# A change to a kernel

A Trainium2 kernel in raw Bass. Each change is traced through the code before it is run; then its result is given, and at the end why.

## The inputs

From the reference program:

~~~python
D_MODEL = 1024
BATCH = 1
SEQ = 1024
DEPTH = 1
DEC_BATCH = 8
DEC_SEQ = 8
PAST_LEN = 256
PAGE_SIZE = 128
N_MEM = 256
A_HEADS = 4
A_QK_DIM = 64
A_V_DIM = 128
A_WIDTH = A_HEADS * A_V_DIM
G_HEADS = 4
G_K_DIM = 64
G_V_DIM = 128
G_WIDTH = G_HEADS * G_V_DIM
G_GATE_RANK = 16
G_GATE_TAU = 16.0
M_HEADS = 4
M_DIM = 128
M_WIDTH = M_HEADS * M_DIM
BRANCH_WIDTH = 512
N_BRANCH = 3
Q_BLOCK = 128
GLA_CHUNK = 64
EPS = 1e-6
IN_SIZES = (A_HEADS * 2 * A_QK_DIM, A_HEADS * 2 * A_QK_DIM, A_WIDTH, A_WIDTH,
            G_HEADS * G_K_DIM, G_HEADS * G_K_DIM, G_WIDTH, G_WIDTH, G_GATE_RANK,
            M_WIDTH, M_WIDTH, N_BRANCH * D_MODEL)
IN_COLS = sum(IN_SIZES)
kernel_name = "hybrid_diffattn_gla_memory_decode_step"
_drawn_inputs = setup_inputs
def setup_inputs(seed: int = 0) -> dict:
    key = jax.random.key(seed)
    ks = jax.random.split(key, 32)
    f32 = jnp.float32
    n_pages = PAST_LEN // PAGE_SIZE
    used = DEC_BATCH * n_pages
    n_pool = used + max(1, used // 4)
    nrm = lambda k, shape, s: jax.random.normal(k, shape, f32) * s
    gain = lambda k, shape: 1.0 + 0.02 * jax.random.normal(k, shape, f32)
    page_table = jax.random.permutation(ks[0], n_pool)[:used].reshape(DEC_BATCH, n_pages).astype(jnp.int32)
    return {
        "x_prompt": nrm(ks[1], (BATCH, SEQ, D_MODEL), 1.0),
        "x_sample": nrm(ks[2], (DEC_BATCH, DEC_SEQ, D_MODEL), 1.0),
        "cache_k_a": nrm(ks[3], (DEPTH, n_pool, PAGE_SIZE, A_HEADS, 2 * A_QK_DIM), 1.0),
        "cache_v_a": nrm(ks[4], (DEPTH, n_pool, PAGE_SIZE, A_HEADS, A_V_DIM), 1.0),
        "page_table": page_table,
        "state_gla": nrm(ks[5], (DEPTH, DEC_BATCH, G_HEADS, G_K_DIM, G_V_DIM), 0.3),
        "cache_mem_k": nrm(ks[6], (DEPTH, DEC_BATCH, N_MEM, M_HEADS, M_DIM), 1.0),
        "cache_mem_v": nrm(ks[7], (DEPTH, DEC_BATCH, N_MEM, M_HEADS, M_DIM), 1.0),
        "mem_prompt": nrm(ks[8], (BATCH, N_MEM, D_MODEL), 1.0),
        "norm_x": gain(ks[9], (DEPTH, D_MODEL)),
        "w_in": nrm(ks[10], (DEPTH, D_MODEL, IN_COLS), D_MODEL ** -0.5),
        "g_qa": gain(ks[11], (DEPTH, A_QK_DIM)),
        "g_ka": gain(ks[12], (DEPTH, A_QK_DIM)),
        "lam": nrm(ks[13], (DEPTH, 4, A_QK_DIM), 0.1),
        "g_oa": gain(ks[14], (DEPTH, A_V_DIM)),
        "w_a2": nrm(ks[15], (DEPTH, G_GATE_RANK, G_HEADS * G_K_DIM), G_GATE_RANK ** -0.5),
        "b_a": nrm(ks[16], (DEPTH, G_HEADS * G_K_DIM), 0.1),
        "g_ob": gain(ks[17], (DEPTH, G_V_DIM)),
        "g_qm": gain(ks[18], (DEPTH, M_DIM)),
        "g_km": gain(ks[19], (DEPTH, M_DIM)),
        "norm_mem": gain(ks[20], (DEPTH, D_MODEL)),
        "w_mkv": nrm(ks[21], (DEPTH, D_MODEL, 2 * M_WIDTH), D_MODEL ** -0.5),
        "w_branch": nrm(ks[22], (DEPTH, N_BRANCH, BRANCH_WIDTH, D_MODEL), BRANCH_WIDTH ** -0.5),
        "w_o": nrm(ks[23], (DEPTH, D_MODEL, D_MODEL), D_MODEL ** -0.5),
    }
def setup_inputs(seed=0):
    import zlib
    import numpy as np
    out = dict(_drawn_inputs(seed))
    spreads = {}
    factors = {'g_qa': 8.0,
     'g_ka': 3.108,
     'lam': 8.0,
     'g_oa': 8.0,
     'g_ob': 8.0,
     'g_qm': 8.0,
     'g_km': 2.905,
     'norm_mem': 2.928}
    for name, (base, spread) in spreads.items():
        noise = np.random.default_rng([zlib.crc32(name.encode()), seed]).standard_normal(out[name].shape)
        drawn = base * np.exp(spread * noise) if base else spread * noise
        out[name] = __import__('jax').numpy.asarray(drawn.astype(out[name].dtype))
    for name, factor in factors.items():
        out[name] = (out[name] * factor).astype(out[name].dtype)
    return out
~~~

## The kernel

This version passes the check below. Parts that the changes do not touch are left out, as marked.

~~~python
import math
from contextlib import ExitStack
import numpy as np
import concourse.bass as bass
from concourse import mybir
F32 = mybir.dt.float32
F32R = mybir.dt.float32r
I32 = mybir.dt.int32
ALU = mybir.AluOpType
ACT = mybir.ActivationFunctionType
AX = mybir.AxisListType
P = 128
D = 1024
KD = D // P
NP_TOK, NS_TOK = 1024, 64
T = NP_TOK + NS_TOK
NMEM = 256
H = 4
W = 512
KW = W // P
NB = 8
# ... lines 22 to 29 left out
C_AQ, C_AK, C_AV, C_AZ = 0, 512, 1024, 1536
C_GQ, C_GK, C_GV, C_GZ, C_GR = 2048, 2304, 2560, 3072, 3584
C_MQ, C_MZ, C_GL = 3600, 4112, 4624
PT = NP_TOK // P
CH = [(0, 364), (364, 364), (728, 360)]
CHW = 364
def shape_tables():
# ... lines 37 to 67 left out
    keep[:, 0:NP_TOK:GC] = 0
    keep[:, NP_TOK::QB] = 0
# ... lines 70 to 72 left out
def heavy_jobs():
    jobs, stage = [], {}
    def add(name, some):
# ... lines 76 to 82 stand in the diff
    add("V", [("rows", "gv", r) for r in range(PT + 1)])
    add("Z", [("cols", "gz", f, c) for f in range(KW) for c in range(3)])
    pairs = lambda br: [(k, br, f, c) for f in range(KD) for c in range(3) for k in ("gate", "up")]
    add("PA", pairs(0))
    add("MZ", [("cols", "mz", f, c) for f in range(KW) for c in range(3)])
    add("Q", [("rows", "mq", r) for r in range(PT + 1)])
    add("PB", pairs(1))
# ... lines 90 to 92 left out
JOBS, STAGE = heavy_jobs()
NORMED = {"mk": 128, "q": 64, "k": 64, "mq": 128}
NJ = [n for n, j in enumerate(JOBS) if j[0] == "rows" and j[1] in NORMED]
KJ = [n for n in NJ if JOBS[n][1] in ("k", "mk")]
ZJ = [n for n, j in enumerate(JOBS) if j[0] == "gate" or (j[0] == "cols" and j[1] in ("az", "gz", "mz"))]
def ring_loads():
    first, last = {}, {}
# ... lines 100 to 107 left out
        last[key] = n
    return [(key, last[key]) for key in first]
LOADS = ring_loads()
LOAD_OF = {key: i for i, (key, _) in enumerate(LOADS)}
STEPS_A = H * PT + NB
# ... lines 113 to 119 stand in the diff
    return [(g, min(g + 4, nb)) for g in range(0, nb, 4)]
def transposed_uses():
    uses = [("norm", n) for n in NJ if n in STAGE["X"]]
    for u in range(1, STEPS_A + 1):
        if u <= H * PT:
            uses += [("a", u - 1, g) for g, _ in groups_A(u - 1)]
# ... lines 126 to 137 left out
TRN = transposed_uses()
# ... lines 139 to 141 left out
ROWS_TILE = lambda r: P if r < PT else NS_TOK
def parts_before(seq, n):
    return sum(1 for x in seq if x < n)
def hybrid_step(nc, x_prompt, x_sample, cache_k, cache_v, page_table, state_gla, mem_k, mem_v,
# ... lines 146 to 152 left out
    def sem(name):
        return ctx.enter_context(nc.semaphore(name))
    xs = x_sample.rearrange("b q d -> (b q) d")
    NMT = NMEM // P
    TILES = [(mem_prompt[0, t * P:(t + 1) * P, :], P) for t in range(NMT)] + \
            [(x_prompt[0, t * P:(t + 1) * P, :], P) for t in range(PT)] + [(xs, NS_TOK)]
    NT = len(TILES)
    with ctx:
        arena_base = -(-nc.sbuf_base // 32) * 32
        arena = sb("arena", [P, 51928])
# ... lines 163 to 168 left out
        def at(off, shape):
            return shaped(arena[:, off:off + int(np.prod(shape))], shape)
        def part(name, off, shape):
            n = int(np.prod(shape))
            t = nc.alloc_sbuf_tensor_at(name, [P, n], F32R, offset=arena_base + 4 * off)
            return shaped(t[:, 0:n], shape)
        def pairs_of(name, places, width):
            return [part(f"{name}{i}_{x}", o + 2 * width * x, [2, width])
                    for i, (o, n) in enumerate(places) for x in range(n)]
# ... lines 178 to 184 stand in the diff
        alibi = at(26368, [H, NP_TOK])
        gqT, gkT = at(30720, [2, T]), at(30720 + 2176, [2, T])
        mqT, mzT = at(30720, [H, T]), at(17408, [KW, T])
        gv = at(17408, [9, W])
# ... lines 189 to 198 stand in the diff
        NSK = PAST + NS_TOK
        kpage = [at(SCR + 1024 * i, [NPG, W]) for i in range(2)]
        vpage = [at(SCR + 2048 + 1024 * i, [NPG, W]) for i in range(2)]
        Ps = [at(SCR + 4096 + 320 * i, [NSK]) for i in range(2)]
        WIN = NS_TOK - QB + NS_TOK * H
        aTs = at(SCR + 4736, [3, WIN])
        otok = at(SCR, [W])
# ... lines 206 to 223 left out
        w_mq = at(SCR + 4352, [KD, W])
        Pm = at(SCR + 4352, [H, NMEM])
        PmT = at(SCR + 5376, [8, P])
        qpadM = at(SCR + 6400, [H, NB, 32])
        kpageM = [at(30720 + 1024 * i, [2, W]) for i in range(2)]
        vpageM = [at(30720 + 2048 + 1024 * i, [2, W]) for i in range(2)]
        PsM = at(30720 + 4096, [NMEM])
# ... lines 231 to 239 stand in the diff
        wg_hi = [[part(f"wg_hi{i}_{x}", o + step * x, [KD // 2, P]) for x in range(2)]
                 for i, (o, step) in enumerate(((35072 + 1536, 2048), (SCR + 7424, 512)))]
        wg_lo = [part(f"wg_lo{i}", 35072 + 2048 * i, [KD, P]) for i in range(2)]
        wu_lo = [part(f"wu_lo{i}", 35072 + 2048 * i + 1024, [KW, P]) for i in range(2)]
        wu_hi = [part(f"wu_hi{i}", 39168 + 512 * i, [KW, P]) for i in range(2)]
        wo_hi, wo_lo = pairs_of("wo_hi", [(0, 4)], D), pairs_of("wo_lo", [(22016, 4)], D)
        m_hi = [part(f"m_hi{i}", 17408 + 1024 * i, [KD, P]) for i in range(2)]
# ... lines 247 to 272 left out
        sc_all = ctx.enter_context(nc.psum_tensor("scores", [P, 4, W], F32))
        HV = [ctx.enter_context(nc.psum_tensor(f"heavy{i}", [P, W], F32)) for i in range(2)]
        TR = ctx.enter_context(nc.psum_tensor("transposed", [P, W], F32))
        OB = ctx.enter_context(nc.psum_tensor("attended", [P, W], F32))
        tmp = [at(TAIL + 728 + 512 + CHW * i, [CHW]) for i in range(2)]
        hv_full = [sem("hv_full0"), sem("hv_full1")]
        hv_free = [sem("hv_free0"), sem("hv_free1")]
        ring_in = [sem("ring_in0"), sem("ring_in1")]
        tm_w = [sem(f"tm_w{i}") for i in range(7)]
# ... lines 282 to 285 left out
        root_done, xn_done, xt_full, xt_done = (sem(k) for k in ("root_done", "xn_done", "xt_full", "xt_done"))
        sq_done, gsum_done, groot_done, nrm_done = (sem(k) for k in ("sq_done", "gsum_done", "groot_done", "nrm_done"))
        tr_full, tr_free = sem("tr_full"), sem("tr_free")
        rows_out = [sem("rows_out0"), sem("rows_out1")]
# ... lines 290 to 306 left out
        m_full, m_max, m_exp, m_ready, om_full, mt_done = (sem(k) for k in ("m_full", "m_max", "m_exp", "m_ready", "om_full", "mt_done"))
        ats_zero, atsm_zero, otok_ready, os_full = sem("ats_zero"), sem("atsm_zero"), sem("otok_ready"), sem("os_full")
        qm_zero, qm_ready, ms_full = sem("qm_zero"), sem("qm_ready"), sem("ms_full")
# ... lines 310 to 315 stand in the diff
        lam_exp, lam_ready = sem("lam_exp"), sem("lam_ready")
        o_full, o_free, osq_done, oroot_done, tail_done = (sem(k) for k in ("o_full", "o_free", "osq_done", "oroot_done", "tail_done"))
        def hv_wait_full(eng, n):
            eng.wait_ge(hv_full[n % 2], n // 2 + 1)
        def hv_wait_free(eng, n):
            eng.wait_ge(hv_free[n % 2], n // 2 + 1)
        def bc(ap, k):
            return ap.unsqueeze(2).to_broadcast([ap.shape[0], ap.shape[1], k])
        def norm_wait(eng, n):
            if JOBS[n][1] in ("k", "mk"):
                eng.wait_ge(nrm_done, KJ.index(n) + 1)
            else:
                hv_wait_free(eng, n)
        def nrm_of(n):
            return (nrmM if JOBS[n][1] == "mq" else nrm)[NJ.index(n) % 2]
        def tanh_reader(n):
# ... lines 332 to 343 stand in the diff
            x = NS_TOK - QB + NS_TOK * h - QB * b
            return buf[:, j, x:x + NS_TOK]
        def z_of(kind):
            return {"az": azT, "gz": gzT, "mz": mzT}[kind]
        def norm_dest(n):
            kind, r = JOBS[n][1], JOBS[n][2]
            dst = {"mk": mkT, "q": qT, "k": kT, "mq": mqT}[kind]
# ... lines 351 to 362 left out
        ROWS_OUT = [16 * sum(1 for n in KJ if NJ.index(n) % 2 == i) for i in range(2)]
# ... lines 364 to 367 left out
        def _(pool):
            for n in STAGE["X"]:
                _, kind, r = JOBS[n]
                if kind in ("k", "mk"):
# ... lines 372 to 374 left out
                    rows = P if kind == "mk" else ROWS_TILE(r)
                    pool.dma_start(dst, nrm_of(n)[0:rows, :]).then_inc(rows_out[NJ.index(n) % 2], 16)
                elif kind in ("v", "mv"):
                    hv_wait_free(pool, n)
                    if kind == "v":
                        dst, src = rows_of(r, va_prompt, va_sample), vA[0:ROWS_TILE(r), r, :]
                    else:
                        dst, src = mv_prompt[0, 0, r * P:(r + 1) * P].rearrange("t h d -> t (h d)"), mv[:, r, :]
# ... lines 383 to 389 stand in the diff
                    if c or h:
                        pool.wait_ge(qpad_ready, H * c + h)
                    pool.tensor_copy(qpadA[64 * c:64 * c + 64, h, :, x:x + 8],
# ... lines 393 to 399 stand in the diff
                pool.wait_ge(new_keys, x + 1)
            pool.wait_ge(pv_done, NU)
            pool.memset(aTs, 0.0).then_inc(ats_zero, 1)
# ... lines 403 to 409 left out
            hv_wait_full(pool, STAGE["Q"][-1])
            pool.memset(qpadM, 0.0).then_inc(qm_zero, 1)
            pool.wait_ge(qm_zero, 1)
            pool.wait_ge(tr_free, TRN["norm", STAGE["Q"][-1]] + 1)
            for h in range(H):
                if h:
                    pool.wait_ge(qm_ready, h)
                pool.tensor_copy(qpadM[:, h, :, 8 * h:8 * h + 8],
                                 mqT[:, h, NP_TOK:T].rearrange("p (b q) -> p b q", b=NB)).then_inc(qm_ready, 1)
            pool.wait_ge(qm_ready, H)
            for s in ("PB", "PM"):
                for n in STAGE[s]:
                    kind, br, f, c = JOBS[n]
                    if kind == "up":
                        x = 3 * KD * (br - 1) + 3 * f + c
                        c0, cw = CH[c]
                        hv_wait_free(pool, n)
                        if x:
                            pool.wait_ge(madd_done, x)
                        pool.tensor_tensor(out=merged[:, f, c0:c0 + cw], in0=merged[:, f, c0:c0 + cw],
                                           in1=tmp[x % 2][:, 0:cw], op=ALU.add).then_inc(madd_done, 1)
            for r in range(PT + 1):
                rows = ROWS_TILE(r)
                for j in range(2):
                    hv_wait_free(pool, STAGE["O"][2 * r + j])
# ... lines 435 to 437 left out
        def _(sp):
            def load_x(t):
                src, n = TILES[t]
                if t >= 2:
                    sp.wait_ge(xn_done, t - 1)
                sp.dma_start(x_in[t % 2][0:n, :], src).then_inc(x_loaded[t % 2], 16)
            def load_slot(i):
                key, _ = LOADS[i]
                if i >= 2:
                    hv_wait_full(sp, LOADS[i - 2][1])
                slot, done = ring[i % 2], ring_in[i % 2]
                if key[0] == "pair":
                    _, br, f = key
                    c0 = C_GL + br * D + f * P
                    sp.dma_start(slot[:, 0:1024].rearrange("p (k n) -> p k n", k=KD),
                                 w_in[0, :, c0:c0 + P].rearrange("(k p) n -> p k n", p=P)).then_inc(done, 16)
# ... lines 454 to 456 left out
                else:
# ... lines 458 to 460 left out
                    sp.dma_start(slot[:, 0:KD * wd].rearrange("p (k n) -> p k n", k=KD),
                                 w_in[0, :, c0:c0 + wd].rearrange("(k p) n -> p k n", p=P)).then_inc(done, 16)
            def load_mem_w(x):
                sp.dma_start(w_mem[:, :, x * W:(x + 1) * W], w_mkv[0, :, x * W:(x + 1) * W]
                             .rearrange("(k p) n -> p k n", p=P)).then_inc(tm_w[6 * x], 16)
# ... lines 466 to 475 left out
            with nc.allow_non_contiguous_dma(reason="gains as columns, 1 K elements in all"):
# ... lines 477 to 480 left out
                for i, src in ((GQM, g_qm), (GOA, g_oa), (GOB, g_ob)):
                    sp.dma_start(gcol[:, i:i + 1], src.rearrange("a d -> d a")).then_inc(consts_in, 16)
# ... lines 483 to 496 stand in the diff
            sp.wait_ge(sc_read, 2 * NU)
            sp.dma_start(past_t, tab["past"]).then_inc(tabs_in, 16)
# ... lines 499 to 519 left out
            sp.dma_start(w_gv, w_in[0, :, C_GV:C_GV + W].rearrange("(k p) n -> p k n", p=P)).then_inc(tm_w[4], 16)
# ... lines 521 to 538 left out
            sp.dma_start(w_mq, w_in[0, :, C_MQ:C_MQ + W].rearrange("(k p) n -> p k n", p=P)).then_inc(tm_w[5], 16)
# ... lines 540 to 557 left out
            for k0, nk, o in OUT_W:
                sp.dma_start(at(o, [nk, D]), w_o[0, k0 * P:(k0 + nk) * P].rearrange("(k p) n -> p k n", p=P))                    .then_inc(wo_in, 16)
            for i in range(PB0 + 10, len(LOADS)):
                load_slot(i)
            hv_wait_full(sp, STAGE["PM"][-1])
            for r in range(PT + 1):
                if r >= 2:
                    hv_wait_free(sp, STAGE["O"][2 * (r - 2) + 1])
                src = x_prompt[0, r * P:(r + 1) * P, :] if r < PT else xs
                sp.dma_start(x_res[r % 2][0:ROWS_TILE(r), :], src).then_inc(xr_in[r % 2], 16)
# ... lines 568 to 572 left out
            for i in range(2):
                sp.wait_ge(rows_out[i], ROWS_OUT[i])
        @block.tensor
        def _(pe):
            def tr_begin(*use):
                if TRN[use]:
                    pe.wait_ge(tr_free, TRN[use])
            def hv_begin(n):
                if n >= 2:
                    hv_wait_free(pe, n - 2)
            def split_product(out, terms):
                for x, (a_hi, a_lo, b_hi, b_lo) in enumerate(terms):
                    nc.tensor.matmul(out, a_hi, b_hi, start=(x == 0), stop=False)
                    nc.tensor.matmul(out, a_hi, b_lo, start=False, stop=False)
                    last = nc.tensor.matmul(out, a_lo, b_hi, start=False, stop=(x == len(terms) - 1))
                return last
            def heavy(n):
                job = JOBS[n]
                bank = HV[n % 2]
                hv_begin(n)
                if job[0] == "rows":
                    _, kind, r = job
                    i = {"mk": 0, "mv": 6, "q": 1, "k": 2, "v": 3, "gv": 4, "mq": 5}[kind]
                    pe.wait_ge(tm_w[i], 16)
                    rows = P if kind in ("mk", "mv") else ROWS_TILE(r)
# ... lines 598 to 607 stand in the diff
                elif job[0] == "out":
                    _, r, j = job
                    rows = ROWS_TILE(r)
                    pe.wait_ge(wo_in, 16 * len(OUT_W))
                    pe.wait_ge(madd_done, 2 * 3 * KD)
                    if is_split(n):
# ... lines 614 to 622 left out
                else:
                    _, kind, f, c = job
                    c0, cw = CH[c]
                    if job[0] == "cols":
# ... lines 627 to 630 left out
                        src, kb, loads = hT, KD, 1 + i // 2
                    else:
                        i = LOAD_OF[("pair", kind, f)]
                        m = P
                        if job[0] == "gate":
                            w, src, kb = ring[i % 2][:, 0:1024].rearrange("p (k n) -> p k n", k=KD), hT, KD
                        else:
                            w = ring[i % 2][:, 1024:1536].rearrange("p (k n) -> p k n", k=KW)
                            src, kb = (azT, gzT, mzT)[kind], KW
                    pe.wait_ge(ring_in[i % 2], slot_count(i))
                    if is_split(n):
                        t, gate = slice(c0, c0 + cw), job[0] == "gate"
# ... lines 643 to 652 left out
                        last.then_inc(hv_full[n % 2], 1)
# ... lines 654 to 659 left out
                last.then_inc(hv_full[n % 2], 1)
            def x_transposes(t):
                rows = TILES[t][1]
                pe.wait_ge(xn_done, t + 1)
                for j in range(2):
                    if t >= 1:
                        pe.wait_ge(xt_done, 2 * (t - 1) + j + 1)
# ... lines 667 to 671 left out
            def norm_transposes(n):
                _, rows = norm_dest(n)
                norm_wait(pe, n)
                tr_begin("norm", n)
                for h in range(H):
                    last = nc.tensor.transpose(TR[:, h * P:h * P + rows], nrm_of(n)[0:rows, h * P:(h + 1) * P],
                                               ident[0:rows, 0:rows])
                last.then_inc(tr_full, 1)
            pe.wait_ge(first_in, 48)
            x_transposes(0)
# ... lines 682 to 691 stand in the diff
                for c in range(2):
                    if u:
                        pe.wait_ge(sc_read, 2 * (u - 1) + c + 1)
                    for j in range(0, nk, W):
                        w = min(W, nk - j)
                        last = nc.tensor.matmul(sc_all[:, 2 * c + j // W, 0:w],
# ... lines 698 to 700 left out
            def weights_transposed(u, g):
# ... lines 702 to 706 left out
                last.then_inc(tr_full, 1)
            def values(u):
# ... lines 709 to 711 left out
                for b in range(i + 1):
                    if b % 4 == 0:
                        pe.wait_ge(tr_free, TRN["a", u, b] + 1)
# ... lines 715 to 738 left out
            def sample_weights(b):
# ... lines 740 to 745 left out
                last.then_inc(tr_full, 1)
            def sample_values(b):
                if b == 0:
                    pe.wait_ge(o_free, PT)
                pe.wait_ge(tr_free, TRN["s", b] + 1)
# ... lines 751 to 765 left out
            def tail_mean(k):
                n, _ = tail_of(k)
                pe.wait_ge(osq_done, k + 1)
# ... lines 769 to 776 stand in the diff
                    scores(u)
                elif u == NU:
                    values(u - 2)
                    pe.wait_ge(sc_read, 2 * NU)
                    page_transposes(0, kpage, k_in, 32)
                elif NU < u < STEPS_A:
# ... lines 783 to 814 left out
            for c, (c0, cw) in enumerate(CH):
                hv_wait_free(pe, STAGE["R"][c])
# ... lines 817 to 824 left out
            def decayed_transposed(r):
# ... lines 826 to 830 left out
                last.then_inc(tr_full, 1)
# ... lines 832 to 982 left out
            for b in range(NB):
# ... lines 984 to 993 left out
                last.then_inc(tr_full, 1)
# ... lines 995 to 1001 left out
        def _(act):
# ... lines 1003 to 1007 left out
            def tr_wait(*use):
                act.wait_ge(tr_full, TRN[use] + 1)
            def heavy(n):
                job = JOBS[n]
                bank = HV[n % 2]
                if job[0] == "rows":
                    _, kind, r = job
                    rows = P if kind in ("mk", "mv") else ROWS_TILE(r)
                    hv_wait_full(act, n)
                    if kind in NORMED:
# ... lines 1018 to 1020 left out
                        nc.scalar.activation(sq[0:rows, :], bank[0:rows, :], ACT.Square).then_inc(sq_done, 1)
                        act.wait_ge(gsum_done, m + 1)
                        nc.scalar.activation(gstat[0:rows, 1, 0:g], gstat[0:rows, 0, 0:g], ACT.Sqrt,
                                             bias=eps[0:rows, :], scale=float(g) / W).then_inc(groot_done, 1)
                    else:
                        dst = {"v": vA, "mv": mv, "gv": gv}[kind][0:rows, r, :]
                        nc.scalar.copy(dst, bank[0:rows, :]).then_inc(hv_free[n % 2], 1)
                elif job[0] == "out":
                    return
                else:
                    _, kind, f, c = job
# ... lines 1032 to 1034 left out
                    hv_wait_full(act, n)
                    if n in ZJ:
                        m = ZJ.index(n)
                        if m >= 2:
                            hv_wait_free(act, tanh_reader(ZJ[m - 2]))
                        out = nc.scalar.activation(tanh[m % 2][:, 0:cw], bank[:, 0:cw], ACT.Tanh, scale=0.5)
                        out.then_inc(hv_free[n % 2] if job[0] == "gate" else tanh_done, 1)
                    elif kind == "gr":
                        nc.scalar.copy(gr[0:16, c0:c0 + cw], bank[0:16, 0:cw]).then_inc(hv_free[n % 2], 1)
                    else:
                        dst, s = (gqT, 0.125) if kind == "gq" else (gkT, 1.0)
                        nc.scalar.mul(dst[:, f, c0:c0 + cw], bank[:, 0:cw], s).then_inc(hv_free[n % 2], 1)
            def row_stat(t):
# ... lines 1048 to 1053 left out
                nc.scalar.activation(rstat[0:n, 1:2], rstat[0:n, 0:1], ACT.Sqrt, bias=eps[0:n, :],
                                     scale=1.0 / D).then_inc(root_done, 1)
            def norm_evict(n):
                dst, rows = norm_dest(n)
                tr_wait("norm", n)
                src = TR[:, :].rearrange("p (h t) -> p h t", h=H)[:, :, 0:rows]
                g = {"q": GQA, "mq": GQM}.get(JOBS[n][1])
                if g is None:
# ... lines 1062 to 1078 stand in the diff
                if k:
                    act.wait_ge(tr_full, TRN["mean", k - 1] + 1)
                nc.scalar.activation(sq[:, 0:H * n], og[:, 0:H * n], ACT.Square).then_inc(osq_done, 1)
            def tail_root(k):
                n, _ = tail_of(k)
# ... lines 1084 to 1086 left out
                nc.scalar.activation(rs_t[:, 0:H * n], TR[:, 0:H * n], ACT.Sqrt, bias=eps[:, :]).then_inc(tr_free, 1)
# ... lines 1088 to 1094 left out
            def weights_evict(u, g):
# ... lines 1096 to 1099 left out
                nc.scalar.copy(aT[u % 2][:, b0 * P:b1 * P], TR[:, 0:(b1 - b0) * P]).then_inc(tr_free, 1)
# ... lines 1101 to 1108 left out
            def sample_evict(b):
# ... lines 1110 to 1113 left out
                    act.wait_ge(ats_zero, 1)
                for j, m in ((0, P), (1, P), (2, NS_TOK)):
                    last = nc.scalar.copy(batch_columns(aTs, j)[0:m],
                                          TR[0:m, 32 * j:32 * j + 32].rearrange("p (h q) -> p h q", h=H))
                last.then_inc(tr_free, 1)
            nc.scalar.activation(lam_sum[:, 2:4], lam_sum[:, 0:2], ACT.Exp).then_inc(lam_exp, 1)
            for i in range(2):
                act.wait_ge(rows_out[i], ROWS_OUT[i])
            for u in range(STEPS_A + 1):
                jobs = heavy_A(u) if u < STEPS_A else []
                if 1 <= u <= NU:
                    if u == NU:
                        act.wait_ge(sc_read, 2 * NU)
                        page_evict(0, kTsA[0], 1)
# ... lines 1128 to 1175 left out
            def decayed_evict(r):
# ... lines 1177 to 1180 left out
                nc.scalar.copy(kdt[0:n, :], TR[0:n, 0:256]).then_inc(tr_free, 1)
# ... lines 1182 to 1291 left out
            for n in STAGE["PM"]:
                kind, _, f, c = JOBS[n]
# ... lines 1294 to 1312 left out
        def _(dve):
# ... lines 1314 to 1318 left out
            def heavy(n):
                job = JOBS[n]
                bank = HV[n % 2]
                if job[0] == "rows":
                    _, kind, r = job
# ... lines 1324 to 1340 left out
                    if n in KJ:
                        hv_wait_free(dve, n)
# ... lines 1343 to 1346 left out
                elif job[0] == "cols":
                    _, kind, f, c = job
# ... lines 1349 to 1352 left out
                    dve.wait_ge(tanh_done, sum(1 for x in ZJ[:m + 1] if JOBS[x][0] == "cols"))
# ... lines 1354 to 1356 left out
                elif job[0] == "up":
                    _, br, f, c = job
                    c0, cw = CH[c]
                    hv_wait_full(dve, n)
                    hv_wait_free(dve, n - 1)
# ... lines 1362 to 1369 left out
                    nc.vector.scalar_tensor_tensor(out=out, in0=tanh[m % 2][:, 0:cw], scalar=1.0,
                                                   in1=bank[:, 0:cw], op0=ALU.add, op1=ALU.mult)                        .then_inc(hv_free[n % 2], 1)
                elif job[0] == "out":
                    _, r, j = job
                    rows = ROWS_TILE(r)
                    hv_wait_full(dve, n)
# ... lines 1376 to 1379 left out
                    nc.vector.tensor_tensor(out=y_row[r % 2][0:rows, j * W:(j + 1) * W], in0=bank[0:rows, :],
                                            in1=x_res[r % 2][0:rows, j * W:(j + 1) * W], op=ALU.add)                        .then_inc(hv_free[n % 2], 1)
# ... lines 1382 to 1389 left out
            def x_evict(t):
                rows = TILES[t][1]
                for j in range(2):
                    dve.wait_ge(xt_full, 2 * t + j + 1)
                    src = sc_all[:, j, :].rearrange("p (k t) -> p k t", k=4)[:, :, 0:rows]
# ... lines 1395 to 1397 left out
                    nc.vector.tensor_tensor(out=dst, in0=src, in1=bc(g, rows), op=ALU.mult).then_inc(xt_done, 1)
# ... lines 1399 to 1406 left out
            settle(nc.vector.tensor_scalar(gcol[:, GOB:GOB + 1], gcol[:, GOB:GOB + 1], 0.25, None, ALU.mult))
            for i in range(2):
                settle(nc.vector.tensor_tensor(out=nrm[1][:, 0:64], in0=nrm[0][:, 128 * i:128 * i + 64],
# ... lines 1410 to 1423 stand in the diff
                elif k == PT:
                    dve.wait_ge(os_full, 1)
# ... lines 1426 to 1429 left out
            def tail_copy(k):
                n, _ = tail_of(k)
# ... lines 1432 to 1438 left out
            def tail_final(k, heads):
# ... lines 1440 to 1443 left out
                if h0 == 0:
                    dve.wait_ge(tr_free, TRN["mean", k] + 1)
                    if k <= PT:
                        c = min((k * P + n - 1) // CHW, 2)
                        for x in range(2):
                            hv_wait_free(dve, STAGE["A"][0] + KW * (c + 1) - 1 - x)
                    else:
                        hv_wait_free(dve, STAGE["Z"][-1])
# ... lines 1452 to 1458 left out
            def softmax_head(u):
                i, h = u // H, u % H
                nk = (i + 1) * P
                if u >= 2:
                    dve.wait_ge(tr_full, TRN["a", u - 2, groups_A(u - 2)[-1][0]] + 1)
# ... lines 1464 to 1474 left out
            def combine(u):
# ... lines 1476 to 1481 left out
                nc.vector.scalar_tensor_tensor(out=p0, in0=p1, scalar=coef[:, 1:2], in1=p0, op0=ALU.mult,
                                               op1=ALU.add).then_inc(a_ready, 1)
            def sample_head(b):
                P_ = Ps[b % 2]
                if b >= 2:
                    dve.wait_ge(tr_full, TRN["s", b - 2] + 1)
# ... lines 1488 to 1566 left out
            def decay_start(r):
                n, L, b, _, _ = tile_views(r)
# ... lines 1569 to 1588 left out
            def level_operands(r, lc, L, ref, diag):
                n, _, b, q, kk = tile_views(r)
# ... lines 1591 to 1611 left out
            def masked_add(r, lc, mask, first, final):
# ... lines 1613 to 1616 left out
                src = sc_all[0:n, lc % 2, 0:H * n].rearrange("p (h t) -> p h t", h=H)
# ... lines 1618 to 1648 left out
            for r in range(PT):
# ... lines 1650 to 1655 left out
                dve.wait_ge(tr_free, TRN["kd", r] + 1)
# ... lines 1657 to 1685 left out
            dve.wait_ge(tr_free, TRN["kd", r] + 1)
# ... lines 1687 to 1696 left out
                    split_keys(r, b % 2, 2 * PT + b + 2, batch_t[0:NS_TOK, b + 2:b + 3])
            tail_copy(2 * PT + 1)
            heavy(STAGE["MZ"][0])
# ... lines 1700 to 1707 stand in the diff
                dve.wait_ge(wh_high, weights_number(br, f) + 1)
                for x in range(2):
                    last = low(wg_lo[i % 2][:, 4 * x:4 * x + 4, :], slot[:, 512 * x:512 * (x + 1)]
                               .rearrange("p (k n) -> p k n", k=KD // 2), wg_hi[f % 2][x])
                if br == 2 and f:
                    last = low(wu_lo[i % 2], slot[:, 1024:1536].rearrange("p (k n) -> p k n", k=KW), wu_hi[i % 2])
# ... lines 1714 to 1720 left out
            for r, n in enumerate(STAGE["Q"]):
                heavy(n)
                if r == PT:
                    hv_wait_full(dve, n)
# ... lines 1725 to 1782 left out
            for n in STAGE["PM"]:
                kind, _, f, c = JOBS[n]
# ... lines 1785 to 1821 left out
        args.append(nc.dram_tensor(name, a.shape, mybir.dt.from_np(a.dtype), kind="ExternalInput").ap())
# ... lines 1823 to 1831 left out
~~~

## The check

Each version is built for the chip and then run in the instruction-level simulator with its race detector on. The run must end, and the outputs must be finite and agree with the reference within bounds. A version can fail by a data race, a semaphore race, a deadlock, NaN or inf, wrong values, a read of memory that it has not written, or a refusal by the build. The simulator fills memory that was never written with NaN and refuses most reads of bytes that still belong to an earlier tile. The race detector takes semaphore waits and drains, with what follows from them, as order. Queue order serves between TensorE's matmuls and transposes, except in the row-tile case below; on another engine it does not order a compute instruction's write after an earlier compute instruction's read, whatever the distance. It also counts as data races, when nothing orders them, two engines on one PSUM bank and 32-partition quadrant, reads included; two matmuls from different row tiles of one tiling mode into one bank and quadrant; and two Pool instructions in which different Q7 cores both read or both write the same 16 partitions, the cores being counted from each operand's start partition. A wait on an engine's compute instruction covers its earlier compute instructions. Most reads of SBUF or PSUM bytes last written under another tensor's name are refused, padding included.

## Change 1, to the kernel above

~~~diff
--- before.py
+++ after.py
@@ -76,7 +76,8 @@
         stage[name] = range(len(jobs), len(jobs) + len(some))
         jobs.extend(some)
     add("X", [("rows", k, t) for t in range(NMEM // P) for k in ("mk", "mv")]
-        + [("rows", k, r) for r in range(PT + 1) for k in ("q", "k", "v")])
+        + [("rows", "v", 0)]
+        + [("rows", k, x) for r in range(PT + 1) for k, x in (("v", r + 1), ("q", r), ("k", r)) if x <= PT])
     add("A", [("cols", "az", f, c) for c in range(3) for f in range(KW)]
         + [("cols", k, f, c) for k in ("gq", "gk") for f in range(2) for c in range(3)])
     add("R", [("cols", "gr", 0, c) for c in range(3)])
@@ -113,7 +114,7 @@
 COPY_AT = {min(H * (k + 1) + 1, H * PT): k for k in range(PT)}
 MEAN_AT = {u + 1: k for u, k in COPY_AT.items()}
 def heavy_A(u):
-    js, n = STAGE["A"], STEPS_A
+    js, n = STAGE["A"], 33
     return [js[x] for x in range(len(js) * min(u, n) // n, len(js) * min(u + 1, n) // n)]
 def groups_A(u):
     nb = u // H + 1
@@ -178,7 +179,7 @@
         hT = at(0, [KD, T])
         qT, kT, vA = at(8704, [H, T]), at(13056, [H, T]), at(17408, [9, W])
         w_mem, hT_mem = at(8704, [KD, 2 * W]), at(17408, [KD, NMEM])
-        wX = [at(22016 + 4096 * i, [KD, W]) for i in range(3)]
+        wX = [at(22016 + 8192 * i + 4096, [KD, W]) for i in range(2)]
         merged = at(8704, [KD, T])
         w_gv = at(8704, [KD, W])
         azT, gzT = at(22016, [KW, T]), at(26368, [KW, T])
@@ -189,10 +190,11 @@
         ring = [at(35072 + 2048 * i, [2048]) for i in range(2)]
         mkT, mv = at(39168, [H, NMEM]), at(39168 + 1024, [2, W])
         SCR = 41216
-        x_in = [at(SCR + 1024 * i, [D]) for i in range(2)]
-        xn = at(SCR + 2048, [D])
-        junk = at(SCR + 3072, [D])
-        nrm = [at(SCR + 4096 + 512 * i, [W]) for i in range(2)]
+        w_av = at(SCR, [KD, W])
+        x_in = [at(SCR + 4096 + 1024 * i, [D]) for i in range(2)]
+        xn = at(SCR + 6144, [D])
+        junk = at(SCR + 8448 + 1240, [D])
+        nrm = [at(SCR + 7168 + 512 * i, [W]) for i in range(2)]
         S = [at(SCR + 2048 * i, [2, NP_TOK]) for i in range(2)]
         aT = [at(SCR + 4096 + 1024 * i, [NP_TOK]) for i in range(2)]
         qpadA = at(SCR + 6144, [H, NB, NS_TOK])
@@ -231,9 +233,12 @@
         kTsM = at(SCR + 4352, [H, NMEM])
         aTsM = at(SCR + 5376, [2, WIN])
         TAIL = SCR + 8448
-        distance = at(TAIL + 1240, [NP_TOK])
+        distance = at(SCR + 2048, [NP_TOK])
         otokM = at(TAIL + 728, [W])
         nrmM = [at(TAIL + 1240 + 512 * i, [W]) for i in range(2)]
+        x_hi = [part(f"x_hi{i}", o, [KD // 2, P]) for i, o in enumerate((38400, SCR + 8192))]
+        wx_hi, wx_lo = ([[part(f"w{k}_{name}{x}", 22016 + 8192 * i + o + 2048 * x, [KD // 2, W]) for x in range(2)]
+                         for i, k in enumerate("qk")] for name, o in (("hi", 0), ("lo", 4096)))
         h_hi = pairs_of("h_hi", [(22016, 2), (SCR, 2)], T)
         h_lo = pairs_of("h_lo", [(0, 4)], T)
         mz_hi, mz_lo = pairs_of("mz_hi", [(26368, 2)], T), pairs_of("mz_lo", [(17408, 2)], T)
@@ -310,6 +315,7 @@
         km_in, vm_in = [sem("km_in0"), sem("km_in1")], [sem("vm_in0"), sem("vm_in1")]
         mtr_full, mts_copied = [sem("mtr_full0"), sem("mtr_full1")], [sem("mts_copied0"), sem("mts_copied1")]
         xr_in, y_out = [sem("xr_in0"), sem("xr_in1")], [sem("y_out0"), sem("y_out1")]
+        x_high, x_split, x_whole, wx_high, wx_split = (sem(k) for k in ("x_high", "x_split", "x_whole", "wx_high", "wx_split"))
         mz_split, h_high = sem("mz_split"), sem("h_high")
         mz_high, h_split, wh_high, w_split = (sem(k) for k in ("mz_high", "h_split", "wh_high", "w_split"))
         wo_high, wo_split, mt_high, mt_split = (sem(k) for k in ("wo_high", "wo_split", "mt_high", "mt_split"))
@@ -332,12 +338,18 @@
             return n if JOBS[n][0] == "cols" else n + 1
         def slot_count(i):
             return 16 * sum(2 if LOADS[x][0][0] == "pair" else 1 for x in range(i % 2, i + 1, 2))
+        V_JOBS = [n for n in STAGE["X"] if JOBS[n][1] == "v"]
+        K_JOBS = [n for n in STAGE["X"] if JOBS[n][1] == "k"]
         def is_split(n):
             j = JOBS[n]
-            return ((j[0] == "gate" and j[1] >= 1) or (j[0] == "up" and j[1] == 2 and j[2] >= 1)
+            return (j[0] == "rows" and j[1] in ("q", "k") or (j[0] == "gate" and j[1] >= 1) or (j[0] == "up" and j[1] == 2 and j[2] >= 1)
                     or (j[0] == "out" and j[1] >= 2))
         def weights_number(br, f):
             return KD * (br - 1) + f
+        def tile_pairs(r):
+            t = slice(r * P, r * P + ROWS_TILE(r))
+            return [(x_hi[x // 2][:, 2 * (x % 2):2 * (x % 2) + 2, 0:ROWS_TILE(r)], h_lo[x][:, :, t],
+                     hT[:, 2 * x:2 * x + 2, t]) for x in range(KD // 2)]
         def batch_columns(buf, j):
             return buf[:, j, NS_TOK - QB:WIN].rearrange("p (h t) -> p h t", h=H)[:, :, 0:QB]
         def batch_window(buf, j, h, b):
@@ -383,7 +395,7 @@
                     pool.dma_start(dst, src).then_inc(out_done, 16)
             pool.memset(qpadA, 0.0).then_inc(qpad_zero, 1)
             pool.wait_ge(qpad_zero, 1)
-            pool.wait_ge(tr_free, TRN["norm", STAGE["X"][-3]] + 1)
+            pool.wait_ge(tr_free, TRN["norm", STAGE["X"][-2]] + 1)
             for c in range(2):
                 for h in range(H):
                     x = 16 * h + 8 * c
@@ -393,7 +405,7 @@
                                      qT[64 * c:64 * c + 64, h, NP_TOK:T].rearrange("p (b q) -> p b q", b=NB))\
                         .then_inc(qpad_ready, 1)
             pool.wait_ge(sc_read, 2 * NU)
-            pool.wait_ge(tr_free, TRN["norm", STAGE["X"][-2]] + 1)
+            pool.wait_ge(tr_free, TRN["norm", STAGE["X"][-1]] + 1)
             pool.wait_ge(qpad_ready, 2 * H)
             for x in range(2):
                 pool.tensor_copy(kTsA[x][:, :, PAST:NSK], kT[:, :, NP_TOK:T]).then_inc(new_keys, 1)
@@ -483,14 +495,16 @@
             sp.dma_start(gka_row[:, :], g_ka[0].partition_broadcast(P)).then_inc(consts_in, 16)
             sp.dma_start(gkm_row[:, :], g_km[0].partition_broadcast(P)).then_inc(consts_in, 16)
             sp.dma_start(nrm[0][:, 0:256], lam[0].rearrange("a d -> (a d)").partition_broadcast(P)).then_inc(consts_in, 16)
-            for i, c in enumerate((C_AQ, C_AK, C_AV)):
-                sp.dma_start(wX[i], w_in[0, :, c:c + W].rearrange("(k p) n -> p k n", p=P))\
+            for i, c in ((0, C_AQ), (2, C_AV), (1, C_AK)):
+                sp.dma_start(w_av if i == 2 else wX[i], w_in[0, :, c:c + W].rearrange("(k p) n -> p k n", p=P))\
                     .then_inc(tm_w[1 + i], 16)
+            for t in range(2, NT):
+                load_x(t)
+            hv_wait_full(sp, V_JOBS[-1])
             sp.dma_start(distance, tab["alibi"]).then_inc(alibi_in, 16)
+            hv_wait_full(sp, STAGE["X"][-1])
             load_slot(0)
             load_slot(1)
-            for t in range(2, NT):
-                load_x(t)
             for i in range(2, 4):
                 load_slot(i)
             sp.dma_start(pt_sb[:, :], page_table.rearrange("(a b) g -> a (b g)", a=1)).then_inc(pt_in, 16)
@@ -598,10 +612,19 @@
                     if kind in ("mk", "mv"):
                         src, w = hT_mem, w_mem[:, :, W * (kind == "mv"):W * (kind == "mv") + W]
                     else:
-                        src, w = hT, {1: wX[0], 2: wX[1], 3: wX[2], 4: w_gv, 5: w_mq}[i]
+                        src, w = hT, {1: None, 2: None, 3: w_av, 4: w_gv, 5: w_mq}[i]
                     if n in STAGE["X"]:
                         t = r + (0 if kind in ("mk", "mv") else NMT)
                         pe.wait_ge(xt_done, 2 * (t + 1))
+                    if is_split(n):
+                        pe.wait_ge(wx_split, i)
+                        pe.wait_ge(x_split, r + 1)
+                        last = split_product(bank[0:rows, :], [
+                            (x_hi[k // 4][:, k % 4, 0:rows], h_lo[k // 2][:, k % 2, r * P:r * P + rows],
+                             wx_hi[i - 1][k // 4][:, k % 4, :], wx_lo[i - 1][k // 4][:, k % 4, :])
+                            for k in range(KD)])
+                        last.then_inc(hv_full[n % 2], 1)
+                        return
                     for k in range(KD):
                         last = nc.tensor.matmul(bank[0:rows, :], src[:, k, r * P:r * P + rows],
                                                 w[:, k, :], start=(k == 0), stop=(k == KD - 1))
@@ -682,10 +705,11 @@
             for n in STAGE["X"]:
                 kind, r = JOBS[n][1], JOBS[n][2]
                 heavy(n)
-                if kind in ("mk", "q") and (t := r + (0 if kind == "mk" else NMT)) + 1 < NT:
+                if kind in ("mk", "v") and (t := r + (0 if kind == "mk" else NMT)) + 1 < NT:
                     x_transposes(t + 1)
                 if n - 1 in NJ:
                     norm_transposes(n - 1)
+            norm_transposes(STAGE["X"][-1])
             def scores(u):
                 i, h = u // H, u % H
                 nk = (i + 1) * P
@@ -769,8 +793,9 @@
                 tr_begin("mean", k)
                 nc.tensor.matmul(TR[:, 0:H * n], meanm[:, :], sq[:, 0:H * n], start=True, stop=True)\
                     .then_inc(tr_full, 1)
-            pe.wait_ge(tr_free, TRN["norm", STAGE["X"][-2]] + 1)
-            hv_wait_free(pe, STAGE["X"][-1])
+            pe.wait_ge(tr_free, TRN["norm", STAGE["X"][-1]] + 1)
+            hv_wait_free(pe, V_JOBS[-1])
+            pe.wait_ge(x_whole, PT + 1)
             for u in range(STEPS_A + 1):
                 jobs = heavy_A(u) if u < STEPS_A else []
                 if u < NU:
@@ -1062,17 +1087,37 @@
                     nc.scalar.copy(dst, src).then_inc(tr_free, 1)
                 else:
                     nc.scalar.activation(dst, src, ACT.Copy, scale=gcol[:, g:g + 1]).then_inc(tr_free, 1)
+            def high_projection(i):
+                act.wait_ge(tm_w[1 + i], 16)
+                for x in range(2):
+                    last = nc.scalar.copy(wx_hi[i][x], wX[i][:, 4 * x:4 * x + 4, :])
+                last.then_inc(wx_high, 1)
+            def high_tile(r):
+                n = ROWS_TILE(r)
+                act.wait_ge(xt_done, 2 * (r + NMT + 1))
+                if r:
+                    act.wait_ge(x_whole, r)
+                for x in range(2):
+                    last = nc.scalar.copy(x_hi[x][:, :, 0:n], hT[:, 4 * x:4 * x + 4, r * P:r * P + n])
+                last.then_inc(x_high, 1)
             act.wait_ge(eps_ready, 1)
             row_stat(0)
             for n in STAGE["X"]:
                 kind, r = JOBS[n][1], JOBS[n][2]
-                if kind in ("mk", "q") and (t := r + (0 if kind == "mk" else NMT)) + 1 < NT:
+                if kind in ("mk", "v") and (t := r + (0 if kind == "mk" else NMT)) + 1 < NT:
                     row_stat(t + 1)
                 if n == NJ[0]:
                     act.wait_ge(consts_ready, 1)
                 heavy(n)
                 if n - 1 in NJ:
                     norm_evict(n - 1)
+                if kind == "mv":
+                    high_projection(r)
+                if n == V_JOBS[0]:
+                    high_tile(0)
+                if kind == "k" and r < PT:
+                    high_tile(r + 1)
+            norm_evict(STAGE["X"][-1])
             def tail_square(k):
                 n, _ = tail_of(k)
                 act.wait_ge(o_free, k + 1)
@@ -1410,14 +1455,40 @@
                                                in1=nrm[0][:, 128 * i + 64:128 * i + 128], op=ALU.mult))
                 settle(nc.vector.reduce_sum(lam_sum[:, i:i + 1], nrm[1][:, 0:64], axis=AX.X))
             nc.vector.tensor_copy(lam_sum[:, 2:4], lam_sum[:, 0:2]).then_inc(consts_ready, 1)
+            def low(out, whole, high):
+                return nc.vector.tensor_tensor(out=out, in0=whole, in1=high.bitcast(F32), op=ALU.subtract)
+            def low_projection(i):
+                dve.wait_ge(wx_high, i + 1)
+                for x in range(2):
+                    last = low(wx_lo[i][x], wX[i][:, 4 * x:4 * x + 4, :], wx_hi[i][x])
+                last.then_inc(wx_split, 1)
+            def low_tile(r):
+                hv_wait_full(dve, V_JOBS[r])
+                dve.wait_ge(x_high, r + 1)
+                for hi, lo, whole in tile_pairs(r):
+                    last = low(lo, whole, hi)
+                last.then_inc(x_split, 1)
+            def whole_tile(r):
+                hv_wait_full(dve, K_JOBS[r])
+                for hi, lo, whole in tile_pairs(r):
+                    last = nc.vector.tensor_tensor(out=whole, in0=hi.bitcast(F32), in1=lo.bitcast(F32), op=ALU.add)
+                last.then_inc(x_whole, 1)
             for n in STAGE["X"]:
                 kind, r = JOBS[n][1], JOBS[n][2]
-                nxt = kind in ("mk", "q") and (t := r + (0 if kind == "mk" else NMT)) + 1 < NT
+                nxt = kind in ("mk", "v") and (t := r + (0 if kind == "mk" else NMT)) + 1 < NT
                 if nxt:
                     x_normed(t + 1)
+                if kind == "k":
+                    whole_tile(r)
                 heavy(n)
                 if nxt:
                     x_evict(t + 1)
+                if kind == "mv":
+                    low_projection(r)
+                if n == V_JOBS[0]:
+                    low_tile(0)
+                if kind == "k" and r < PT:
+                    low_tile(r + 1)
             def o_ready(k):
                 if k < PT:
                     dve.wait_ge(pv_done, H * (k + 1))
@@ -1700,8 +1771,6 @@
             tail_final(2 * PT + 1, (0, H))
             for n in list(STAGE["MZ"])[1:]:
                 heavy(n)
-            def low(out, whole, high):
-                return nc.vector.tensor_tensor(out=out, in0=whole, in1=high.bitcast(F32), op=ALU.subtract)
             def low_weights(br, f):
                 i = LOAD_OF[("pair", br, f)]
                 slot = ring[i % 2]
~~~

### Trace

1. Hunks in order.
- Stage X: `mk0,mv0,mk1,mv1,v0`, then `v(r+1),q(r),k(r)`.
- `heavy_A`: 24 jobs over 33 steps.
- `wX`: two tiles at 26112 and 34304 (words).
- `w_av` at SCR; `x_in`, `xn`, `junk`, `nrm` moved.
- `distance` to SCR+2048; new F32R tensors `x_hi`, `wx_hi`, `wx_lo`.
- Five new semaphores.
- `V_JOBS`, `K_JOBS`, `is_split` for q and k, `tile_pairs`.
- Pool: `tr_free` indices [-2], [-1].
- SP: load order, waits before `distance` and `load_slot(0)`.
- PE: split product for q/k; transposes on "v"; last `norm_transposes`; `x_whole` wait.
- ACT: `high_projection`, `high_tile`, last `norm_evict`.
- DVE: `low_projection`, `low_tile`, `whole_tile`; `low` moved up.

2. Job numbers: 0 mk0, 1 mv0, 2 mk1, 3 mv1, 4 v0, 5 v1, 6 q0, 7 k0, 8 v2, 9 q1, 10 k1. In general v(r+1)=5+3r, q(r)=6+3r, k(r)=7+3r up to r=7 (26, 27, 28); then q8=29, k8=30. So [-2] is q8 and [-1] is k8, as the Pool and PE waits need. Job 30 has no successor in the loop, and the added `norm_transposes`/`norm_evict` serve it.

3. Layout in words. wq_hi 22016–26112, wq_lo 26112–30208 (over `wX[0]`), wk_hi 30208–34304, wk_lo 34304–38400 (over `wX[1]`). `x_hi[0]` 38400–38912, below `mkT` at 39168. `w_av` 41216–45312, `x_in` 45312–47360, `xn` 47360–48384, `nrm` 48384–49408, `x_hi[1]` 49408–49920, `junk` 50904–51928, which ends exactly at the arena's 51928. The arena does not grow, and these ranges are disjoint among themselves. `x_hi[1]` reaches 256 words into TAIL (49664); the other users of 49664–49920 are left out.

4. Weight split. ACT waits `tm_w[1+i]`≥16, and writes `wx_hi[i]`. DVE waits `wx_high`≥i+1, reads `wX[i]` rows 4x..4x+3 and writes the same bytes as `wx_lo[i][x]`, element for element. ACT's read of `wX[i]` precedes that write through `wx_high`. PE waits `wx_split`≥1 for q (i=1) and ≥2 for k (i=2); these come from the steps after mv0 and mv1. After the split nothing reads `wX` under the arena name, since the dictionary holds None for 1 and 2.

5. Tile split, r=0. `high_tile(0)` waits `xt_done`≥6, the eviction of tile t=2 (done by DVE at job 3? No: `nxt` holds for mk and v only, so mk1 at job 2 has t=1 and evicts tile 2). v0 at job 4 waits the same 6. `low_tile(0)` waits `hv_full` of v0, so PE's arena-name read of `hT` columns 0..127 ends before `h_lo` overwrites them; `x_high`≥1 covers ACT's read. `h_lo[x]` is at 2·T·x with shape [2,T], exactly `hT[:, 2x:2x+2]`. In `tile_pairs`, `x_hi[x//2][:, 2*(x%2):+2]` is k-block 2x, 2x+1, and PE uses `x_hi[k//4][:, k%4]` with `h_lo[k//2][:, k%2]`: consistent.

6. Could `x_hi` be rewritten under a reader? `high_tile(r+1)` waits `x_whole`≥r+1. `whole_tile(r)` waited `hv_full` of k(r), which covers the earlier q(r) matmuls, and its own reads end with the increment. `x_high`, `x_split` and `x_whole` each have a single incrementing engine.

7. Same-engine pairs on DVE. `whole_tile(r)` reads `lo` written by `low_tile(r)` and writes bytes that `low_tile` read. Chain: `x_split` → PE q(r), k(r) → `hv_full` → DVE wait. Ordered. Within `whole_tile` the four instructions touch different k-blocks. The restored `hT` carries the arena name again, and stage A reads it after `pe.wait_ge(x_whole, PT + 1)`: nine increments, r=0..8, value 9.

8. Deadlock, middle trip r=3: jobs 14 v4, 15 q3, 16 k3. PE 14 needs `xt_done`≥14 (tile 6, evicted by DVE at v3, job 11) and bank free from job 12. PE 15 needs `x_split`≥4, given by DVE after job 13 (k2): `low_tile(3)` needs v3 full and `x_high`≥4, which ACT gives after its `heavy(13)` and `norm_evict(12)`, with `x_whole`≥3 from DVE's `whole_tile(2)` placed before its `heavy(13)`. `norm_evict(12)` needs PE's `norm_transposes(12)`, issued after PE's job 13 and needing DVE's `heavy(12)`. `x_transposes(7)` after PE 14 needs `x_normed(7)`, issued by DVE at job 14 after `low_tile(3)`; that needs nothing later on PE. `row_stat(7)` on ACT follows `high_tile(3)`. No cycle. At the first trip, v0 then v1: ACT runs `high_tile(0)`, DVE evicts tile 3 then `low_tile(0)`; PE 5 needs `xt_done`≥8, met. At v8, t=10 and t+1=11 is not below NT=11.

9. Do `qT`, `kT`, `vA` overwrite `w_mem`/`hT_mem` too early? v0's copy into `vA` (over `hT_mem`) follows `hv_full` of job 4, which covers jobs 0..3. The q0 eviction is later still.

10. SP. `ring[0]` 35072–37120 and `ring[1]` 37120–39168 overlay wk_lo and `x_hi[0]`. `load_slot(0)` and `load_slot(1)` follow `hv_wait_full(sp, STAGE["X"][-1])`, job 30, which covers every PE read of wk_lo and `x_hi[0]`, and through `wx_split`, `x_split` the ACT writes and `low_tile(8)`. Question: is the last reader of `x_hi[0]` covered? `whole_tile(8)` on DVE waits on the same `hv_full` of `K_JOBS[8]`=30 and then reads `x_hi[0][:, :, 0:64]` at words 38400 onward, which is `ring[1]` offset 1280 upward. SP never waits on `x_whole`. Slot 1's load writes `slot[:, 0:KD * wd]`. The width `wd` is set in left-out lines. A slot holds 2048 = KD·256 words. The az jobs run f=0..3 inside each c, so all four f blocks are live in two slots at once, as `load_slot(0)`, `load_slot(1)` and a reuse wait on `LOADS[i-2][1]` allow: two blocks of 128 columns per slot, wd=256, the full 2048 words. With one block per slot, slot 2 would wait for the last use of f=0 (c=2) while f=2 at c=0 needs it, a deadlock in the passing code. So the DMA writes 37120–39168, including 38400–38912. It and DVE's `whole_tile(8)` read are both released by the one increment, with no order between them.

11. `distance` at 43264–44288 lies inside `w_av`; its load waits on v8 full, the last reader. It also is `S[1][:, 0]`; the reader of `distance` and the writer of `alibi` (26368, over wq_lo) are left out, as are the first writes to `S[1]`.

12. Pool's `memset(qpadA)` at SCR+6144 for 2048 words covers 47360–49408, now `xn` and `nrm`. It follows the loop's last action, the issue of the k8 DMA that reads `nrm_of(30)`, with no wait on `rows_out` between. The Trainium skill, "DMA: Bandwidth & Descriptors", states that only the completion semaphore says a DMA has landed. Before the change `nrm` ended at SCR+5120, clear of `qpadA`. Now the memset writes `nrm[0]`, `nrm[1]` while that DMA may still read, and PE's `norm_transposes(30)` reads the same `nrm` after `nrm_done`, also unordered with the memset. The lines between the loop and the memset are printed in the hunk: `dma_start(...).then_inc(out_done, 16)` then the memset. This race rests on printed lines alone.

13. `heavy_A` with n=33 ends its jobs by u=32; u≥33 gives an empty range. PE, ACT and DVE share the function.

14. Weighing. Counts and waits of the split close. Two unordered pairs remain at the end of stage X: the `qpadA` memset against readers of the moved `nrm`, present on every schedule, and the `ring[1]` load against `whole_tile(8)`. Both are data races met before any output check; the version is forecast to fail by a data race.

Verdict before the run: it fails with a data race (chance of passing: 7 in 100).

### Result

The version failed with a data race.

~~~text
RaceCondition: Single-core race (core 0)
WRITE(arena) without proper synchronization with prior op READ(x_hi0_49) which is DVE instruction #194, but this WRITE is only synchronized with DVE instructions through #190. The current op is SDMA packets on HWDGE queue of SP (qSPDynamicHW) engines 0,1,2,3,4,5,6,7,8,9,10,11,12,13,14,15 (#36 on engine 0).
Prior Instruction I-8941 : DVE TensorTensor wait:S[hv_full0]>=16 out=[dt.float32@arena_set+1024:[[51928, 128], [1088, 2], [1, 64]]] in=[dt.float32@x_hi0_49_set:[[512, 128], [128, 2], [1, 64]], dt.float32@h_lo0_0_63_set+1024:[[2176, 128], [1088, 2], [1, 64]]] op=AluOpType.add 
Current Instruction I-416 :  SP DMACopy out=[dt.float32@arena_set+37120:[[51928, 128], [256, 8], [1, 256]]] in=[dt.float32@w_in_set+1792:[[7696, 128], [985088, 8], [1, 256]]] queue=qSPDynamicHW mode=Copy oob_is_err=True cce_op=AluOpType.bypass single_packet=False ant_dge_precooked=True  update:S[ring_in1]+=16
~~~

## Trying a fix

Step 10 found the reported fault: `whole_tile(8)` reads `x_hi0_49` after `hv_full0`>=16, and SP's `ring_in1` load writes from word 37120. SP must wait `x_whole` at `PT + 1`. Step 12's Pool memset is the same slip: it must wait for the k8 DMA and the transposes reading `nrm`.

~~~diff
--- before.py
+++ after.py
@@ -394,7 +394,9 @@
                         dst, src = mv_prompt[0, 0, r * P:(r + 1) * P].rearrange("t h d -> t (h d)"), mv[:, r, :]
                     pool.dma_start(dst, src).then_inc(out_done, 16)
+            for i in range(2):
+                pool.wait_ge(rows_out[i], ROWS_OUT[i])
+            pool.wait_ge(tr_free, TRN["norm", STAGE["X"][-1]] + 1)
             pool.memset(qpadA, 0.0).then_inc(qpad_zero, 1)
             pool.wait_ge(qpad_zero, 1)
-            pool.wait_ge(tr_free, TRN["norm", STAGE["X"][-2]] + 1)
             for c in range(2):
                 for h in range(H):
@@ -504,4 +506,5 @@
             sp.dma_start(distance, tab["alibi"]).then_inc(alibi_in, 16)
             hv_wait_full(sp, STAGE["X"][-1])
+            sp.wait_ge(x_whole, PT + 1)
             load_slot(0)
             load_slot(1)
~~~

`x_whole` reaches 9 only after the last read of `x_hi`, and nothing DVE needs for it comes from the ring loads. The full `rows_out` counts end the DMA reads of `nrm`; `tr_free` for job 30 ends PE's reads of `nrm` and `xn`. None of these waits depends on a later Pool or SP action, so a deadlock is unlikely. The left-out users of `alibi`, `distance` and the tail words remain the main risk. Chance of passing: 71 in 100.

The patched version passed the check.

The pass confirms that, with these two hunks, the simulator's race detector finds nothing unordered; the patched version was not run on a chip. The `x_whole` wait cures the reported fault. No run tested the Pool hunk alone, so it is not proven. The patch gives up the overlap of the first ring loads with `whole_tile(8)`, and of the memset with the last eviction. Moving `x_hi[0]` out of `ring[1]` was another place to mend.

## Why change 1 failed

The rule comes from the check: between a VectorE read and a DMA write, only semaphore waits and drains, with what follows from them, give order. One increment that releases both the reader and the writer orders neither against the other. Before the change `x_hi` did not exist, and the three `wX` tiles ended at 34304, below the ring at 35072.

The Trainium skill, "Trainium Architecture — The Big Picture", calls unsynchronised access to the same memory a real hazard. On a chip the DMA could replace `x_hi0` with weights before DVE reads it and corrupt the sample tokens' `hT` (not run).

The trace in hindsight. Step 10 decided it. Its `wd`=256 was inferred around left-out lines, and the message confirms it.

Step 14 listed the memset race of step 12 first and did not rank the two; the detector reported the ring race first. No run shows the memset race by itself, since the patched version mends both together; it rests on the printed lines. Step 12 is wrong in one detail: the DMA with `out_done` is in the branch for v and mv inside the loop, and nothing stands between the loop and the memset. The k8 DMA is in the other branch and reads `nrm[1]` alone, because job 30 has index 19 in `NJ`. Step 11 (`distance` inside `S[1]`, `alibi` over wq_lo) and the TAIL overlap in step 3 rested on left-out lines. The patched version keeps those placements and passes, which settles both for the simulator only.

To carry over. When a new buffer overlays one that a later DMA refills, list the last access to the new buffer on every engine. A wait on the matmul's semaphore does not cover a VectorE reader that the same increment releases, so the DMA must also wait on that reader's own increment or on one ordered after it.
